# A change to a kernel

A Trainium2 kernel in raw Bass. Each change is traced through the code before it is run; then its result is given, and at the end why.

## The inputs

From the reference program:

~~~python
D_MODEL = 1024
BATCH = 1
SEQ = 256
DEPTH = 2
MOBA_HEADS = 8
HEAD_DIM = 64
MOBA_BLOCK = 256
MOBA_TOPK = 3
MOBA_Q_CHUNK = 16
MLA_HEADS = 8
MLA_Q_LORA = 384
MLA_KV_LORA = 256
MLA_NOPE = 64
MLA_ROPE = 32
MLA_V = 64
ROPE_THETA = 10000.0
DIFF_HEADS = 4
DIFF_QK = 64
DIFF_V = 2 * DIFF_QK
PLE_DIM = 256
Q_BLOCK = 128
NORM_EPS = 1e-5
NEG = -1e30
MOBA_W = MOBA_HEADS * HEAD_DIM
MLA_W = MLA_HEADS * MLA_V
DIFF_W = DIFF_HEADS * DIFF_V
DIFF_QK_W = DIFF_HEADS * 2 * DIFF_QK
IN_SIZES = (MOBA_W, MOBA_W, MOBA_W, MOBA_W,
            MLA_Q_LORA, MLA_KV_LORA, MLA_ROPE, MLA_W,
            DIFF_QK_W, DIFF_QK_W, DIFF_W, DIFF_W)
IN_WIDTH = sum(IN_SIZES)
N_BRANCH = 3
ALPHA = (2 * DEPTH) ** 0.25
BETA = (8 * DEPTH) ** -0.25
D_MIX = D_MODEL
GROUP_DIM = 64
W_A = D_MIX // 4
W_SSD = D_MIX // 2
W_CONF = D_MIX - W_A - W_SSD
A_CONV = 3
SSD_HEAD_DIM = 64
SSD_HEADS = W_SSD // SSD_HEAD_DIM
SSD_GROUPS = 2
SSD_STATE = 128
SSD_CONV = 4
SSD_CHUNK = 128
CONF_KERNEL = 31
def setup_inputs(seed=0):
    out = dict(first_inputs(seed))
    for name, value in second_inputs(seed + 1).items():
        if name != "x":
            out[name + "_2"] = value
    return out
def setup_inputs(seed=0):
    import zlib
    import numpy as np
    out = dict(_drawn_inputs(seed))
    spreads = {}
    factors = {'mla_q_norm_g': 8.0,
     'mla_kv_norm_g': 8.0,
     'diff_lambda': 2.862,
     'diff_subln_g': 8.0,
     'b_merge': 8.0,
     'conf_ln_g_2': 4.339,
     'conf_ln_b_2': 5.741,
     'norm_final_2': 8.107,
     'conv_ssd_b_2': 3.349,
     'ssd_norm_w_2': 3.432,
     'norm_ffn_2': 2.703}
    for name, (base, spread) in spreads.items():
        noise = np.random.default_rng([zlib.crc32(name.encode()), seed]).standard_normal(out[name].shape)
        drawn = base * np.exp(spread * noise) if base else spread * noise
        out[name] = __import__('jax').numpy.asarray(drawn.astype(out[name].dtype))
    for name, factor in factors.items():
        out[name] = (out[name] * factor).astype(out[name].dtype)
    return out
~~~

## The kernel

This version passes the check below. Parts that the changes do not touch are left out, as marked.

~~~python
from contextlib import ExitStack
import numpy as np
import concourse.bass as bass
from concourse import mybir
F32 = mybir.dt.float32
ACT = mybir.ActivationFunctionType
ALU = mybir.AluOpType
AX = mybir.AxisListType
P = 128
S = 256
TT = S // P
D = 1024
DT = D // P
LAYERS = 2
# ... lines 15 to 17 left out
MLA_D = HD + ROPE
# ... lines 19 to 29 left out
BANKS = 4
# ... lines 31 to 79 left out
    def at(self, turn, n):
        return turn * self.per + n
class Groups:
# ... lines 83 to 87 left out
    def index(self, name):
        return self.names.index(name)
# ... lines 90 to 93 left out
    def wait_full(self, eng, turn, name):
        eng.wait_ge(self.full.h, self.full.at(turn, self.index(name) + 1))
        return self.index(name) % BANKS
    def drained_by(self, name):
        return self.drained[self.owner[self.index(name)]].h
    def wait_drained(self, eng, turn, name):
        g = self.index(name)
        s = self.drained[self.owner[g]]
        eng.wait_ge(s.h, s.at(turn, self.nth(g)))
    def wait_bank(self, eng, turn, name):
        g = self.index(name)
        if g >= BANKS:
            self.wait_drained(eng, turn, self.names[g - BANKS])
# ... lines 107 to 155 left out
def build_kernel(nc, a, out):
    ctx = ExitStack()
    with ctx:
# ... lines 159 to 164 left out
        def signal(name, per=0):
            return Signal(sem(name), per)
        bank = [ctx.enter_context(nc.psum_tensor(f"bank{i}", [P, 512], F32)) for i in range(8)]
# ... lines 168 to 174 left out
        xT = sb("xT", [P, DT, S])
# ... lines 176 to 178 left out
        sq = sb("sq", [P, DT, S])
# ... lines 180 to 212 left out
        pleT, merged = aqk, dqk
        r1, ou = qb, kb
# ... lines 215 to 249 left out
        hh = sb_r("h_high", [P, DT, S], m3)
        hl = sb_r("h_low", [P, DT, S], m3)
        m3.close()
        htok = sb("htok", [P, TT, D], m2)
# ... lines 254 to 259 left out
        xgh = sb_r("gathered_high", [P, DT, P], m2)
        xgl = sb_r("gathered_low", [P, DT, P], m2)
# ... lines 262 to 274 left out
        h_part, hh_ready, hl_ready = (signal(n, 4) for n in ("h_tiles_ready", "h_high_ready", "h_low_ready"))
# ... lines 276 to 279 left out
        ones_set = sem("ones_set")
        x0_full, x0_taken = sem("x_transposed"), sem("x_taken")
        x_ready = signal("x_ready", DT)
# ... lines 283 to 285 left out
        dr_v = signal("drained_by_vector", sum(o == "v" for _, o in ORDER1))
        G1 = Groups([x for x in ORDER1 if x[0] not in STEPS], full, dr_a, dr_v)
# ... lines 288 to 297 left out
        halfb = signal("half_bias", 1)
        rope_q, kroped, kall = signal("q_roped", 4), signal("k_roped", 1), signal("k_rope_spread", 1)
        mgd = signal("merged", 8)
# ... lines 301 to 307 stand in the diff
        def slot_e(u):
            return (u + RING) % RING_E
        def expert_unit(u, cols, k):
            return ring_e[:, slot_e(u), 0:k * cols].rearrange("p (k n) -> p k n", n=cols)
        def views(b, n=2):
            return bank[b][:, :].rearrange("p (t s) -> p t s", t=n)
# ... lines 314 to 355 left out
        full2 = signal("group2_full", len(ORDER2))
        over_ready = signal("over_list_ready")
        @block.sync
        def _(sp):
            sp.dma_start(cst[:, :], a["cst"]).then_inc(cst_in, 16)
            sp.dma_start(sq[:, :, :].rearrange("p (t a) s -> p t (a s)", t=TT),
                         a["x"][0].rearrange("(t p) d -> p t d", p=P)).then_inc(x_in, 16)
            with sp.Fori(0, LAYERS) as layer:
                for u, (name, c0, cols, k) in enumerate(UNITS1):
                    s, n = slot_freed(KINDS1, u) if u >= RING else (w_free, u + 1)
                    sp.wait_ge(s.h, s.at(layer, n))
                    src = {"p": "p", "w_a": "w_branch_a", "w_b": "w_branch_b", "w_c": "w_branch_c",
                           "w_pg": "w_ple_gate", "w_uq": "mla_w_uq", "w_ukv": "mla_w_ukv"}.get(name, name)
                    dram = a[src][bass.ds(layer, 1), 0:k * P, c0:c0 + cols] if name != "p" else \
# ... lines 370 to 377 left out
            def at_step(first, n):
                return slice(first, first + n) if isinstance(first, int) else bass.ds(first, n)
# ... lines 380 to 420 left out
                             h[:, :, :].rearrange("p (t a) s -> p t (a s)", t=TT)[:, t, :]).then_inc(out_done, 16)
            sp.wait_ge(out_done, 16 * TT)
        d2a = signal("drained2_by_scalar", sum(o == "a" for _, o in ORDER2))
# ... lines 424 to 430 stand in the diff
        dtb_r = signal("dt_spread", 1)
        em_exp, em_r = signal("decay_exp", 4), signal("decay_cb", 4)
        cf_sum, cf_sq, cf_std, cf_half, cf_t, cf_done = (signal(n, 1) for n in (
# ... lines 434 to 436 left out
        x_up = signal("x_updated")
        pad0 = sem("pads_cleared")
        b1_end = (LAYERS + 1) * DT
# ... lines 440 to 453 left out
        nrm = {n: signal("final_" + n) for n in ("sq", "full", "eps", "std", "rstd", "h")}
        fin_full = signal("result_full")
        @block.tensor
        def _(pe):
# ... lines 458 to 464 left out
            def split_project(b, slot, lo_at, x, count, wait_x=None):
                wh, wl = (w[:, slot, :].rearrange("p (k n) -> p k n", n=S) for w in (whi, wlo))
                for t in range(2):
                    pe.wait_ge(lo_done.h, lo_at + t)
                    cols = slice(t * P, (t + 1) * P)
                    for kk in range(DT):
# ... lines 471 to 474 left out
                        ins = mm(views(b)[:, t, :], wl[:, kk, cols], x[0][:, kk, :], False, kk == DT - 1)
                    ins.then_inc((used if t == 0 else count).h, 1)
            def split_values(b, slot, lo_at, x, count):
                wh, wl = (w[:, slot, :].rearrange("p (k n) -> p k n", n=S) for w in (whi, wlo))
                pe.wait_ge(lo_done.h, lo_at + 1)
                for t in range(TT):
                    rows = slice(t * P, (t + 1) * P)
                    for kk in range(DT):
                        mm(views(b)[:, t, :], x[0][:, kk, rows], wh[:, kk, :], kk == 0, False)
                        mm(views(b)[:, t, :], x[1][:, kk, rows], wh[:, kk, :], False, False)
                        ins = mm(views(b)[:, t, :], x[0][:, kk, rows], wl[:, kk, :], False, kk == DT - 1)
# ... lines 486 to 488 left out
            xtok = sq[:, :, :].rearrange("p (t a) s -> p t (a s)", t=TT)
# ... lines 490 to 496 left out
            def layer_body(layer):
# ... lines 498 to 504 left out
                def take(cols, k):
                    u = turn_to("plain")
                    s = landed[u % RING]
                    pe.wait_ge(s.h, s.at(layer, 16 * (u // RING + 1)))
                    return unit_view(u % RING, cols, k)
                def take_split(name):
                    turn_to("split")
                    q = splits[0]
                    splits[0] += 1
                    assert SPLIT1[q] == name
# ... lines 515 to 524 stand in the diff
                def values(name, w, x, k):
                    b = begin(name)
                    for t in range(TT):
# ... lines 528 to 531 left out
                def scores(n):
# ... lines 533 to 536 left out
                    elif kind == "diff":
# ... lines 538 to 545 left out
                    def qk(m):
# ... lines 547 to 549 left out
                        part = slice(HD * (m % 2), HD * (m % 2) + HD)
# ... lines 551 to 586 left out
                def wait_x(pair):
                    pe.wait_ge(xl_ready.h, xl_ready.at(layer, pair + 1))
                for name, who in ORDER1:
# ... lines 590 to 625 left out
                    elif name[:2] == "pl":
                        j = int(name[2])
                        if j == 0:
                            w = take(1024, 2)
                            G1.wait_drained(pe, layer, "pt")
                        project(name, w[:, :, 256 * j:256 * j + 256], peT, 2)
                    elif name[:2] == "uq":
                        if name == "uq0":
                            pe.wait_ge(ms_done.h, ms_done.at(layer, 1))
                        project(name, take(192, 3), cn, 3, m=MLA_D)
                    elif name[:1] == "r":
                        if name == "rk":
                            G1.wait_drained(pe, layer, "mc2")
                            src, width = kr[0:MLA_D, :], S
                        else:
                            j = int(name[2])
                            G1.wait_drained(pe, layer, f"uq{j}")
                            src, width = qb[0:MLA_D, 2 * j:2 * j + 2, :], 2 * S
                        b = begin(name)
                        mm(bank[b][0:MLA_D, 0:width], cst[0:MLA_D, C_ROT:C_ROT + MLA_D], src,
                           True, True).then_inc(full.h, 1)
                    elif name[:2] == "kn":
                        j = int(name[2])
                        if j == 0:
                            w = take(1024, 2)
# ... lines 651 to 657 left out
                    elif name[:2] == "mv":
# ... lines 659 to 665 left out
                    elif name[:2] == "dn":
# ... lines 667 to 671 left out
                    elif name[:2] in ("ba", "bb", "bc"):
                        j, c = int(name[2]), "abc".index(name[1])
                        if j % 2 == 0:
                            w = take(512, 4)
                        if j == 0:
# ... lines 677 to 698 stand in the diff
                        split_project(begin(name), *take_split(name), wait_x if name == "aq0" else None)
                assert unit[0] == len(UNITS1)
            with pe.Fori(0, LAYERS) as layer:
# ... lines 702 to 713 left out
            def take(cols, k):
                u = turn_to("plain")
                unit_wait(pe, first_units + u)
                return unit_view(u % RING, cols, k)
            def take_split(count):
# ... lines 719 to 721 left out
                return q % 2, 2 * (first_splits + q) + 1, (hh, hl), count
            def wait_h(k):
                return lambda pair: pe.wait_ge(hl_ready.h, hl_ready.at(k, pair + 1))
            def mixer(m):
                def begin(name):
                    return G2.wait_bank(pe, m, name)
                def project(name, w, x, k=DT):
                    b = begin(name)
                    for t in range(2):
                        for kk in range(k):
# ... lines 732 to 747 stand in the diff
                        for t in range(TT):
                            for kk in range(DT):
                                ins = mm(bank[b][:, 8 * t:8 * t + 8], h[:, kk, t * P:(t + 1) * P],
                                         w[:, kk, :], kk == 0, kk == DT - 1)
                        ins.then_inc(full2.h, 1)
                    elif name == "acs":
# ... lines 754 to 758 left out
                        mm(bank[b][:, 8:16], cst[:, C_TRI:C_TRI + P], x[:, 1, :], False, True).then_inc(
                            full2.h, 1)
                    elif name[:3] == "acb":
# ... lines 762 to 769 left out
                        ins.then_inc(full2.h, 1)
                    elif name[:2] == "xt":
# ... lines 772 to 777 left out
                        ins.then_inc(full2.h, 1)
                    elif name[:2] == "cb":
# ... lines 780 to 784 left out
                        mm(bank[b][:, S:S + P], xc[:, 4 + g, P:S], xc[:, 6 + g, P:S], True, True).then_inc(full2.h, 1)
                    elif name in ("cm", "cv"):
# ... lines 787 to 789 left out
                        mean(name, gc if name == "cm" else sq, (0, 1) if name == "cm" else (4, 5), 0, KV_LORA).then_inc(full2.h, 1)
                    elif name[:2] == "ys":
                        j = int(name[2])
                        if j == 0:
                            G2.wait_drained(pe, m, "xt1")
                        pe.wait_ge(em_r.h, em_r.at(m, 2 * j + 2))
                        b = begin(name)
                        for hh in range(4 * j, 4 * j + 4):
                            dst = views(b)[HD * (hh % 2):HD * (hh % 2) + HD, (hh % 4) // 2, :]
                            mm(dst, xdt[:, 0, hh * HD:(hh + 1) * HD], em[:, hh, 0:S], True, False)
                            ins = mm(dst[:, P:S], xdt[:, 1, hh * HD:(hh + 1) * HD], em[:, hh, S:S + P], False, True)
                        ins.then_inc(full2.h, 1)
                    elif name == "gn":
                        pe.wait_ge(yz_sq.h, yz_sq.at(m, 1))
                        begin(name)
                        mean(name, sq, (0, 1), 0, KV_LORA)
                        mean(name, sq, (2, 3), 1, KV_LORA).then_inc(full2.h, 1)
                    elif name[:2] == "wo":
                        if name == "wo0":
                            G2.wait_drained(pe, m, "ab")
                            pe.wait_ge(yn_done.h, yn_done.at(m, 1))
                            pe.wait_ge(cf_done.h, cf_done.at(m, 1))
                        project(name, take(256, 8), cat)
# ... lines 813 to 820 stand in the diff
                    pe.wait_ge(nrm["h"].h, n - 1)
            def down(w, x):
                for kk in range(2):
                    for t in range(DT):
# ... lines 825 to 834 left out
            pe.wait_ge(hl_ready.h, hl_ready.at(1, 4))
            with pe.Fori(0, FD // 2) as jj:
                for u in range(6):
                    owed[0] = owed_by(ffn_at + u)
                    if u < 4:
                        q = len(SPLIT2) + u
                        split_project(u, q % 2, jj * 8 + (2 * (first_splits + q) + 1), (hh, hl), ff_full)
# ... lines 842 to 851 left out
            down(take(1024, 2), hf[:, 0]).then_inc(ff_down.h, 1)
            mixer(1)
            norm(2)
            w = take(8, 8)
            for t in range(TT):
                for kk in range(DT):
                    ins = mm(bank[1][:, 8 * t:8 * t + 8], h[:, kk, t * P:(t + 1) * P], w[:, kk, :],
                             kk == 0, kk == DT - 1)
# ... lines 860 to 973 left out
        def _(act):
            def fn(dst, src, func, **kw):
                return nc.scalar.activation(dst, src, func, **kw)
# ... lines 977 to 995 left out
            for b in range(4):
                act.wait_ge(x0_full, b + 1)
                copy(xT[:, 2 * b:2 * b + 2, :], views(b)).then_inc(x_ready.h, 2)
            def layer_body(layer):
                def drain(name, dst, scale=1.0, rows=slice(0, P)):
# ... lines 1001 to 1024 left out
                def gate_tanh(names, first):
                    for i, name in enumerate(names):
# ... lines 1027 to 1029 left out
                        fn(tmp[:, i, :], bank[b][:, :], ACT.Tanh, scale=0.5).then_inc(z_tanh.h, 1)
# ... lines 1031 to 1053 left out
                fn(lam[:, 0:2], lam[:, 0:2], ACT.Exp).then_inc(lame.h, 1)
# ... lines 1055 to 1069 left out
                for i, name in enumerate(("mc0", "mc1")):
                    b = G1.wait_full(act, layer, name)
                    copy(cq[:, 2 * i:2 * i + 2, :], views(b))
                    fn(gates[:, 2 * i:2 * i + 2, :], views(b), ACT.Square).then_inc(dr_a.h, 1)
# ... lines 1074 to 1077 left out
                fn(gates[:, 4, :], views(b)[:, 0, :], ACT.Square)
                copy(kr[HD:MLA_D, :], views(b)[HD:MLA_D, 1, :]).then_inc(dr_a.h, 1)
                G1.wait_drained(act, layer, "ms")
                fn(rstd[:, 0:2, :], rstd[:, 0:2, :], ACT.Sqrt).then_inc(ms_std.h, 1)
# ... lines 1082 to 1087 left out
                for j in range(4):
                    drain(f"uq{j}", qb[0:MLA_D, 2 * j:2 * j + 2, :], MLA_D ** -0.5, slice(0, MLA_D))
                for j in range(4):
                    drain(f"kn{j}", kb[0:HD, 2 * j:2 * j + 2, :], 1.0, slice(0, HD))
# ... lines 1092 to 1094 left out
                copy(kb[HD:MLA_D, :, :], kr[HD:MLA_D, :].unsqueeze(1).broadcast_to([ROPE, HEADS, S])).then_inc(
# ... lines 1096 to 1100 left out
                fn(gates[:, 0:4, :], y[:, 8:12, :], ACT.Square).then_inc(dn_sq.h, 1)
# ... lines 1102 to 1108 left out
                fn(rstd[:, :, :], rstd[:, :, :], ACT.Sqrt).then_inc(dn_std.h, 1)
# ... lines 1110 to 1121 left out
                for j in range(4):
                    b = G1.wait_full(act, layer, f"pg{j}")
                    if j >= 2:
                        act.wait_ge(r2_ready.h, r2_ready.at(layer, j - 1))
# ... lines 1126 to 1133 stand in the diff
                    act.wait_ge(normed.h, normed.at(layer, t + 1))
                    fn(xT[:, t, :], r1[:, t, :], ACT.Identity, bias=par[:, P_LB + t:P_LB + t + 1]).then_inc(
# ... lines 1136 to 1141 stand in the diff
            def after(m, name):
                i = m * (len(SPLIT2) + 2 * FD) + SPLIT2.index(name)
                def free(t):
                    if t == 0:
                        act.wait_ge(used.h, first_splits + i + 1)
                    else:
                        G2.wait_full(act, m, name)
                if i + 2 < len(split_at2):
                    split2(i + 2, free)
            def high_parts(k):
                for n in range(4):
# ... lines 1153 to 1163 stand in the diff
                b = G2.wait_full(act, m, "gg")
                fn(ta[:, 0], views(b), ACT.Tanh, scale=0.5).then_inc(d2a.h, 1)
                after(m, "gg")
                after(m, "gv")
                b = G2.wait_full(act, m, "ac")
# ... lines 1169 to 1172 left out
                for j in range(4):
                    b = G2.wait_full(act, m, f"xb{j}")
# ... lines 1175 to 1177 left out
                for j in range(4):
                    act.wait_ge(xc_half.h, xc_half.at(m, j + 1))
                    fn(xth[:, 2 * j:2 * j + 2, :], xc[:, 2 * j:2 * j + 2, :], ACT.Tanh).then_inc(xc_t.h, 1)
                act.wait_ge(dt_neg.h, dt_neg.at(m, 1))
                act.wait_ge(par2_in.h, par2_in.at(m, par2_in.per))
                fn(bc[:, 8:16], bc[:, 8:16], ACT.Exp)
                fn(dtt[:, 2, :], dtt[:, 1, :], ACT.Exp).then_inc(dte.h, 1)
                act.wait_ge(dt_w.h, dt_w.at(m, 1))
                fn(dtt[:, 4, :], dtt[:, 3, :], ACT.Ln).then_inc(dtl.h, 1)
                for j in range(2):
                    b = G2.wait_full(act, m, f"z{j}")
                    if j == 0:
                        G2.wait_drained(act, m, "gv")
                    fn(ta[:, j], views(b), ACT.Tanh, scale=0.5).then_inc(z_t.h, 1)
                for j in range(4):
                    G2.wait_drained(act, m, f"acb{j}")
                    fn(em[:, 2 * j:2 * j + 2, :], em[:, 2 * j:2 * j + 2, :], ACT.Exp).then_inc(em_exp.h, 1)
                for g in range(2):
                    b = G2.wait_full(act, m, f"cb{g}")
                    copy(cbm[:, g, :], bank[b][:, 0:384]).then_inc(d2a.h, 1)
                G2.wait_drained(act, m, "cm")
                fn(sq[:, 4:6, :], gc[:, :, :], ACT.Square).then_inc(cf_sq.h, 1)
                G2.wait_drained(act, m, "cv")
                fn(rs2[:, 1, :], rs2[:, 1, :], ACT.Sqrt).then_inc(cf_std.h, 1)
                act.wait_ge(yz_r.h, yz_r.at(m, 1))
                fn(sq[:, 0:4, :], cat[:, 2:6, :], ACT.Square).then_inc(yz_sq.h, 1)
                G2.wait_drained(act, m, "gn")
                fn(rs2[:, 2:4, :], rs2[:, 2:4, :], ACT.Sqrt).then_inc(yz_std.h, 1)
                act.wait_ge(cf_half.h, cf_half.at(m, 1))
                fn(yt[:, :, :], gc[:, :, :], ACT.Tanh).then_inc(cf_t.h, 1)
                if m == 0:
# ... lines 1209 to 1219 stand in the diff
                def free(t):
                    if t == 0:
                        act.wait_ge(used.h, jj * 4 + (first_splits + len(SPLIT2) + g + 1))
# ... lines 1223 to 1225 left out
            with act.Fori(0, FD // 2) as jj:
                for half in range(2):
                    act.wait_ge(ff_full.h, jj * 4 + (2 * half + 1))
                    fn(ta[:, half], views(2 * half), ACT.Tanh, scale=0.5).then_inc(ff_t.h, 1)
                    after_up(jj, 2 * half)
                    after_up(jj, 2 * half + 1)
            act.wait_ge(ff_full.h, 2 * FD - 1)
            fn(ta[:, 0], views(0), ACT.Tanh, scale=0.5).then_inc(ff_t.h, 1)
# ... lines 1234 to 1240 stand in the diff
            for n in range(4):
                act.wait_ge(htok_full.h, n + 1)
                copy(htok[:, n // 2, (n % 2) * 512:(n % 2) * 512 + 512], bank[4 + n][:, :]).then_inc(htok_ready.h, 1)
# ... lines 1244 to 1246 left out
            def tanh(turn, s):
                act.wait_ge(g_full.h, turn * HS + s + 1)
                fn(ta[:, 0], views(0), ACT.Tanh, scale=0.5).then_inc(mo_t.h, 1)
# ... lines 1250 to 1304 left out
        def _(dve):
            link_at = [0, 0]
            def tt_(dst, x, z, op):
                return nc.vector.tensor_tensor(dst, x, z, op)
# ... lines 1309 to 1319 left out
            def layer_body(layer):
                turn[0] = layer
                def drain(name, dst):
                    b = G1.wait_full(dve, layer, name)
                    nc.vector.tensor_copy(dst, views(b)).then_inc(dr_v.h, 1)
# ... lines 1325 to 1352 left out
                def silu2(name, i, k):
                    b = G1.wait_full(dve, layer, name)
                    dve.wait_ge(z_tanh.h, z_tanh.at(layer, k + 1))
                    stt(zs[:, 2 * k:2 * k + 2, :], tmp[:, i, :].rearrange("p (t s) -> p t s", t=2), 1.0,
                        views(b), ALU.add, ALU.mult).then_inc(dr_v.h, 1)
# ... lines 1358 to 1360 left out
                def x_low(i):
                    dve.wait_ge(xh_ready.h, xh_ready.at(layer, i + 1))
                    pair = slice(2 * i, 2 * i + 2)
                    tt_(xl[:, pair, :], xT[:, pair, :], xh[:, pair, :].bitcast(F32), ALU.subtract).then_inc(
                        xl_ready.h, 1)
                for i in range(4):
                    dve.wait_ge(x_ready.h, x_ready.at(layer, 2 * i + 2))
                    nc.vector.tensor_copy(xh[:, 2 * i:2 * i + 2, :], xT[:, 2 * i:2 * i + 2, :]).then_inc(
# ... lines 1369 to 1389 left out
                ts(rstd[:, 0:2, :], views(b), 1e-6, None, ALU.add).then_inc(dr_v.h, 1)
# ... lines 1391 to 1397 left out
                def rope(name, dst, j):
                    b = G1.wait_full(dve, layer, name)
                    n = 1 if name == "rk" else 2
                    r = slice(HD, MLA_D)
                    def table(c):
                        return cst[r, c:c + S].unsqueeze(1).broadcast_to([ROPE, n, S])
                    got = bank[b][r, 0:n * S].rearrange("p (t s) -> p t s", t=n)
                    turned = rot[r, j % 2, 0:n * S].rearrange("p (t s) -> p t s", t=n)
                    tt_(turned, got, table(C_SIN), ALU.mult).then_inc(dr_v.h, 1)
# ... lines 1407 to 1412 left out
                for t in range(TT):
                    b = G1.wait_full(dve, layer, f"mv{t}")
                    nc.vector.tensor_copy(mv[:, t, :], bank[b][:, :]).then_inc(dr_v.h, 1)
# ... lines 1416 to 1426 left out
                for j in range(2):
                    b = G1.wait_full(dve, layer, f"dn{j}")
                    ts(rstd[:, 2 * j:2 * j + 2, :], views(b), 1e-5, None, ALU.add).then_inc(dr_v.h, 1)
# ... lines 1430 to 1436 left out
                for c, br in enumerate("abc"):
                    for j in range(4):
# ... lines 1439 to 1441 left out
                        dst = merged[:, 2 * j:2 * j + 2, :]
                        if c == 0:
                            stt(dst, g, 1.0, views(b), ALU.add, ALU.mult).then_inc(dr_v.h, 1)
                            continue
                        u = tmp[:, j % 2, :].rearrange("p (t s) -> p t s", t=2)
                        stt(u, g, 1.0, views(b), ALU.add, ALU.mult).then_inc(dr_v.h, 1)
                        G1.wait_drained(dve, layer, f"b{br}{j}")
                        if c == 2:
                            dve.wait_ge(mgd.h, mgd.at(layer, j + 1))
                        tt_(dst, dst, u, ALU.add).then_inc(mgd.h, 1)
                for j in range(4):
                    G1.wait_drained(dve, layer, f"ou{j}")
                    stt(r1[:, 2 * j:2 * j + 2, :], xT[:, 2 * j:2 * j + 2, :], ALPHA, ou[:, 2 * j:2 * j + 2, :],
                        ALU.mult, ALU.add).then_inc(r_ready.h, 1)
                for j in range(4):
                    G1.wait_drained(dve, layer, f"pg{j}")
                    u = tmp[:, j % 2, :].rearrange("p (t s) -> p t s", t=2)
                    link(stt(u, u, 1.0, pleT[:, 2 * j:2 * j + 2, :], ALU.add, ALU.mult))
# ... lines 1460 to 1467 stand in the diff
                link(nc.vector.reciprocal(rstd[:, 0, :], rstd[:, 0, :]))
                for t in range(DT):
                    stt(r1[:, t, :], r1[:, t, :], par[:, P_LG + t:P_LG + t + 1], rstd[:, 0, :],
                        ALU.mult, ALU.mult).then_inc(normed.h, 1)
            dve.wait_ge(x0_full, 4)
            with dve.Fori(0, LAYERS) as layer:
# ... lines 1474 to 1485 stand in the diff
                dve.wait_ge(par2_in.h, par2_in.at(m, par2_in.per))
                for c0, c1 in ((Q_CS, Q_DS), (Q_CC, Q_CCB), (Q_CG, Q_CB + 2)):
# ... lines 1488 to 1491 left out
                dve.wait_ge(std_ready.h, std_ready.at(m, 1))
                link(nc.vector.reciprocal(rs2[:, 0, :], rs2[:, 0, :]))
                for t in range(DT):
                    ins = stt(h[:, t, :], xT[:, t, :], q2[:, Q_NM + t:Q_NM + t + 1], rs2[:, 0, :],
# ... lines 1496 to 1502 stand in the diff
                stt(gp[:, :, CONF_TAPS - 1:], ta[:, 0], 1.0, views(b), ALU.add, ALU.mult).then_inc(d2v.h, 1)
                G2.wait_drained(dve, m, "gv")
                def conv(dsts, srcs, cols, bias, k0, k1):
                    for k in range(k0, k1):
                        for dst, src, c, bb in zip(dsts, srcs, cols, bias):
                            x = src[:, k:k + S]
                            if k == 0 and bb is not None:
                                ins = ts(dst, x, q2[:, c:c + 1], q2[:, bb:bb + 1], ALU.mult, ALU.add)
                            elif k == 0:
# ... lines 1512 to 1522 left out
                G2.wait_drained(dve, m, "ac")
                tt_(ap_[:, :, A_TAPS - 1:], acs_b[:, :, :], views(b), ALU.mult).then_inc(d2v.h, 1)
                G2.wait_drained(dve, m, "ax")
# ... lines 1526 to 1529 left out
                for j in range(4):
                    G2.wait_drained(dve, m, f"xb{j}")
# ... lines 1532 to 1538 left out
                tt_(v2, bank[b][:, 0:16].rearrange("p (t e) -> p t e", t=TT),
                    bc[:, 0:8].unsqueeze(1).broadcast_to([P, TT, 8]), ALU.add).then_inc(d2v.h, 1)
                G2.wait_drained(dve, m, "dt")
# ... lines 1542 to 1554 left out
                stt(dtt[:, 7, :].rearrange("p (t e) -> p t e", t=TT),
                    dtt[:, 6, :].rearrange("p (t e) -> p t e", t=TT), -1.0,
                    bc[:, 8:16].unsqueeze(1).broadcast_to([P, TT, 8]), ALU.mult, ALU.mult).then_inc(dta.h, 1)
                dve.wait_ge(dta.h, dta.at(m, 1))
                nc.vector.tensor_copy(dtb[:, :, :, :].rearrange("p t e k -> p (t e) k"),
                                      dtt[:, 7, :].unsqueeze(2).broadcast_to([P, TT * 8, P])).then_inc(dtb_r.h, 1)
# ... lines 1561 to 1570 left out
                G2.wait_drained(dve, m, "acs")
                for j in range(4):
                    b = drain(f"acb{j}")
                    mask = cst[:, C_MASKT:C_MASKT + S]
                    for t in range(2):
                        e = 2 * j + t
                        stt(em[:, e, 0:S], views(b)[:, t, :], acs[:, 0, e:e + 1], mask, ALU.subtract, ALU.add)
                        ins = stt(em[:, e, S:384], views(b)[:, t, P:S], acs[:, 1, e:e + 1], mask[:, 0:P],
                                  ALU.subtract, ALU.add)
                    ins.then_inc(d2v.h, 1)
                for t in range(TT):
                    b = drain(f"xt{t}")
                    tt_(xdt[:, t, :].rearrange("p (e d) -> p e d", d=HD),
                        bank[b][:, :].rearrange("p (e d) -> p e d", d=HD),
                        dtt[:, 6, 8 * t:8 * t + 8].unsqueeze(2).broadcast_to([P, 8, HD]), ALU.mult).then_inc(d2v.h, 1)
                for j in range(4):
                    dve.wait_ge(em_exp.h, em_exp.at(m, j + 1))
                    G2.wait_drained(dve, m, f"cb{j // 2}")
                    tt_(em[:, 2 * j:2 * j + 2, :], em[:, 2 * j:2 * j + 2, :],
                        cbm[:, j // 2:j // 2 + 1, :].broadcast_to([P, 2, 384]), ALU.mult).then_inc(em_r.h, 1)
                b = drain("cm")
                tt_(gc[:, :, :], gc[:, :, :], views(b)[:, 0:1, :].broadcast_to([P, 2, S]), ALU.subtract).then_inc(d2v.h, 1)
# ... lines 1593 to 1601 left out
                G2.wait_drained(dve, m, "ys1")
# ... lines 1603 to 1621 left out
                for j in range(4):
                    b = drain(f"wo{j}")
                    tt_(xT[:, 2 * j:2 * j + 2, :], xT[:, 2 * j:2 * j + 2, :], views(b), ALU.add).then_inc(d2v.h, 1)
                G2.wait_drained(dve, m, "wo3")
# ... lines 1626 to 1629 left out
            def norm(n, dst, w):
                dve.wait_ge(nrm["full"].h, n)
                ts(rs2[:, 0, :], views(0)[:, 0, :], 1e-5, None, ALU.add).then_inc(nrm["eps"].h, 1)
                dve.wait_ge(nrm["std"].h, n)
                link(nc.vector.reciprocal(rs2[:, 0, :], rs2[:, 0, :]))
                for t in range(DT):
# ... lines 1636 to 1643 stand in the diff
                for j in range(4):
                    tt_(xT[:, 2 * j:2 * j + 2, :], xT[:, 2 * j:2 * j + 2, :], views(4 + j), ALU.add).then_inc(x_up.h, 1)
            mixer(0)
# ... lines 1647 to 1661 left out
            dve.wait_ge(x_up.h, 4)
            mixer(1)
            norm(2, h, Q_NF)
            def spread(x):
                return x.broadcast_to([P, TT, 8])
            desc = cst[:, C_DESC:C_DESC + 8].unsqueeze(1).broadcast_to([P, TT, 8])
            dve.wait_ge(rt_full.h, 1)
            link(nc.vector.tensor_copy(lg[:, :, 0, :], bank[1][:, 0:16].rearrange("p (t e) -> p t e", t=TT)))
            def choose(src, to, top):
                link(nc.vector.tensor_reduce(lg[:, :, 4, top:top + 1], lg[:, :, src, :], AX.X, ALU.max))
                link(tt_(lg[:, :, to, :], lg[:, :, src, :], spread(lg[:, :, 4, top:top + 1]), ALU.is_equal))
# ... lines 1673 to 1678 left out
            tt_(lg[:, :, 5, 0:1], lg[:, :, 4, 1:2], lg[:, :, 4, 0:1], ALU.subtract).then_inc(rt_top.h, 1)
# ... lines 1680 to 1691 left out
            slots = cst[:, C_IOTA:C_IOTA + P].unsqueeze(1).broadcast_to([P, TT, P])
            def pick_slots(turn, where, e):
                tt_(pick[:, :, :], slots, where[:, :, bass.ds(e, 1)].broadcast_to([P, TT, P]),
                    ALU.is_equal).then_inc(picked.h, 1)
                dve.wait_ge(picked.h, picked.at(turn, 1))
            def pick_gates(e):
                tt_(pickg[:, :, :], pick[:, :, :], gmat[:, :, bass.ds(e, 1)].broadcast_to([P, TT, P]),
# ... lines 1699 to 1720 left out
            def low(turn, q, s=0):
                u = [n for n, kind in enumerate(KINDS_E) if kind == "split"][q]
                for k in (0, 2):
                    dve.wait_ge(eh_done.h, turn * 56 + s * 8 + (2 * q + k // 2 + 1))
                    tt_(quarter(ewl[:, q % 2], k), quarter(ring_e[:, slot_e(u)], k),
                        quarter(ewh[:, q % 2], k).bitcast(F32), ALU.subtract).then_inc(ev_done.h, 1)
            def gathered_low(turn, half):
                dve.wait_ge(xg_ready.h, xg_ready.at(turn, half + 1))
                part = slice(4 * half, 4 * half + 4)
                tt_(xgl[:, part, :], views(5 + half, 4), xgh[:, part, :].bitcast(F32), ALU.subtract).then_inc(
                    xgl_ready.h, 1)
            def expert(turn, ahead=None):
# ... lines 1733 to 1751 left out
                nc.vector.tensor_copy(ye[:, 512:D], bank[4][:, :]).then_inc(ye_v.h, 1)
                if ahead is not None:
                    gathered_low(ahead, 1)
                for j, b in enumerate((0, 1, 2, 7)):
                    dve.wait_ge(comb_full.h, comb_full.at(turn, j + 1))
                    tt_(xT[:, 2 * j:2 * j + 2, :], xT[:, 2 * j:2 * j + 2, :], views(b), ALU.add).then_inc(comb.h, 1)
# ... lines 1758 to 1784 left out
        def _(pool):
            nc.gpsimd.memset(ones[:, 0], 1.0 / D).then_inc(ones_set, 1)
# ... lines 1787 to 1795 left out
            def low(slot, q_slot, hi_at):
                for t in range(2):
                    pool.wait_ge(hi_done.h, hi_at + t)
                    nc.gpsimd.tensor_tensor(half_of(wlo[:, q_slot, :], t), half_of(ring[:, slot, :], t),
                                            half_of(whi[:, q_slot, :], t).bitcast(F32), ALU.subtract).then_inc(
# ... lines 1801 to 1803 left out
            with pool.Fori(0, LAYERS) as layer:
                pool.wait_ge(x_ready.h, x_ready.at(layer, DT))
# ... lines 1806 to 1813 left out
            for m in range(LAYERS):
                if m == 0:
                    pool.wait_ge(x_ready.h, b1_end)
# ... lines 1817 to 1819 left out
                else:
                    pool.wait_ge(x_up.h, 4)
# ... lines 1822 to 1831 left out
            def low_e(turn, q, s=0):
                u = [n for n, kind in enumerate(KINDS_E) if kind == "split"][q]
                for k in (0, 2):
                    pool.wait_ge(eh_done.h, turn * 56 + s * 8 + (2 * q + k // 2 + 1))
                    nc.gpsimd.tensor_tensor(quarter(ewl[:, q % 2], k), quarter(ring_e[:, slot_e(u)], k),
                                            quarter(ewh[:, q % 2], k).bitcast(F32), ALU.subtract).then_inc(
# ... lines 1838 to 1888 left out
~~~

## The check

Each version is built for the chip and then run in the instruction-level simulator with its race detector on. The run must end, and the outputs must be finite and agree with the reference within bounds. A version can fail by a data race, a semaphore race, a deadlock, NaN or inf, wrong values, a read of memory that it has not written, or a refusal by the build. The simulator fills memory that was never written with NaN and refuses most reads of bytes that still belong to an earlier tile.

## Change 1, to the kernel above

~~~diff
--- before.py
+++ after.py
@@ -301,7 +301,8 @@
         r_ready = signal("r_ready", 4)
         r2_ready = signal("r_gated", 4)
         ln_sq, ln_std, normed = (signal(n, k) for n, k in (
-            ("ln_squares", 1), ("ln_std", 1), ("ln_scaled", DT)))
+            ("ln_squares", 4), ("ln_std", 1), ("ln_scaled", DT)))
+        centred = signal("ln_centred", 3)
         vlink = signal("vector_step", 34)
         def unit_view(slot, cols, k):
             return ring[:, slot, 0:k * cols].rearrange("p (k n) -> p k n", n=cols)
@@ -424,7 +425,7 @@
         d2v = signal("drained2_by_vector", sum(o == "v" for _, o in ORDER2))
         G2 = Groups(ORDER2, full2, d2a, d2v)
         par2_in = signal("mixer_params_landed", 16)
-        sq_ready, std_ready = signal("norm_squares", 1), signal("norm_std", 1)
+        sq_ready, std_ready = signal("norm_squares", 4), signal("norm_std", 1)
         xc_half, xc_t, xc_done = signal("xbc_conv", 4), signal("xbc_tanh", 4), signal("xbc_done", 4)
         z_t = signal("gate_z_tanh", 2)
         dte, dtl, dta = signal("dt_exp", 1), signal("dt_ln", 1), signal("dt_done", 1)
@@ -515,10 +516,12 @@
                     return q % 2, lo_done.at(layer, 2 * q + 1), (xh, xl), full
                 def begin(name):
                     return G1.wait_bank(pe, layer, name)
-                def project(name, w, x, k, m=P):
+                def project(name, w, x, k, m=P, wait_x=None):
                     b = begin(name)
                     for t in range(2):
                         for kk in range(k):
+                            if wait_x and t == 0 and kk % 2 == 0:
+                                wait_x(kk // 2)
                             ins = mm(views(b)[0:m, t, :], w[:, kk, t * m:(t + 1) * m], x[:, kk, :],
                                      kk == 0, kk == k - 1)
                     ins.then_inc(full.h, 1)
@@ -677,22 +680,18 @@
                             pe.wait_ge(gated.h, gated.at(layer, {"a": 1, "c": 2, "b": 3}[name[1]]))
                         project(name, w[:, :, 256 * (j % 2):256 * (j % 2) + 256], y[:, 4 * c:4 * c + 4, :], 4)
                     elif name[:2] == "ou":
-                        if name == "ou0":
-                            pe.wait_ge(mgd.h, mgd.at(layer, 8))
-                        project(name, take(256, 8), merged, 8)
+                        project(name, take(256, 8), merged, 8, wait_x=None if name != "ou0" else (
+                            lambda j: pe.wait_ge(mgd.h, mgd.at(layer, 5 + j))))
                     elif name[:2] == "pg":
-                        if name == "pg0":
-                            pe.wait_ge(r_ready.h, r_ready.at(layer, 4))
-                        project(name, take(256, 8), r1, 8)
+                        project(name, take(256, 8), r1, 8, wait_x=None if name != "pg0" else (
+                            lambda j: pe.wait_ge(r_ready.h, r_ready.at(layer, 1 + j))))
                     elif name in ("lm", "lv"):
-                        if name == "lm":
-                            pe.wait_ge(r2_ready.h, r2_ready.at(layer, 4))
-                        else:
-                            pe.wait_ge(ln_sq.h, ln_sq.at(layer, 1))
                         b = begin(name)
                         owed[0] = w_free if name == "lm" else None
-                        src = merged if name == "lm" else sq
+                        src, ready = (merged, r2_ready) if name == "lm" else (sq, ln_sq)
                         for kk in range(DT):
+                            if kk % 2 == 0:
+                                pe.wait_ge(ready.h, ready.at(layer, kk // 2 + 1))
                             ins = mm(views(b)[:, 0, :], ONES[D], src[:, kk, :], kk == 0, kk == DT - 1)
                         ins.then_inc(full.h, 1)
                     else:
@@ -732,16 +731,18 @@
                             ins = mm(views(b)[:, t, :], w[:, kk, t * P:(t + 1) * P], x[:, kk, :],
                                      kk == 0, kk == k - 1)
                     ins.then_inc(full2.h, 1)
-                def mean(name, src, tiles, t=0, width=D):
+                def mean(name, src, tiles, t=0, width=D, wait_x=None):
                     b = G2.index(name) % BANKS
                     for n, kk in enumerate(tiles):
+                        if wait_x and kk % 2 == 0:
+                            wait_x(kk // 2)
                         ins = mm(views(b)[:, t, :], ONES[width], src[:, kk, :], n == 0, n == len(tiles) - 1)
                     return ins
                 for name, _ in ORDER2:
                     if name == "ms":
-                        pe.wait_ge(sq_ready.h, sq_ready.at(m, 1))
                         begin(name)
-                        mean(name, sq, range(DT)).then_inc(full2.h, 1)
+                        mean(name, sq, range(DT), wait_x=lambda j: pe.wait_ge(
+                            sq_ready.h, sq_ready.at(m, j + 1))).then_inc(full2.h, 1)
                     elif name == "dt":
                         w = take(8, 8)
                         b = begin(name)
@@ -813,8 +814,9 @@
                     else:
                         split_project(begin(name), *take_split(full2), wait_h(2 * m) if name == "gg" else None)
             def norm(n):
-                pe.wait_ge(nrm["sq"].h, n)
                 for kk in range(DT):
+                    if kk % 2 == 0:
+                        pe.wait_ge(nrm["sq"].h, 4 * (n - 1) + kk // 2 + 1)
                     ins = mm(views(0)[:, 0, :], ONES[D], sq[:, kk, :], kk == 0, kk == DT - 1)
                 ins.then_inc(nrm["full"].h, 1)
                 if n > 1:
@@ -1126,8 +1128,12 @@
                     fn(tmp[:, j % 2, :], bank[b][:, :], ACT.Tanh, scale=0.5).then_inc(dr_a.h, 1)
                     if j >= 2:
                         after(f"mg{8 + j}")
-                G1.wait_drained(act, layer, "lm")
-                fn(sq[:, :, :], r1[:, :, :], ACT.Square).then_inc(ln_sq.h, 1)
+                for j in range(4):
+                    if j < 3:
+                        act.wait_ge(centred.h, centred.at(layer, j + 1))
+                    else:
+                        G1.wait_drained(act, layer, "lm")
+                    fn(sq[:, 2 * j:2 * j + 2, :], r1[:, 2 * j:2 * j + 2, :], ACT.Square).then_inc(ln_sq.h, 1)
                 G1.wait_drained(act, layer, "lv")
                 fn(rstd[:, 0, :], rstd[:, 0, :], ACT.Sqrt).then_inc(ln_std.h, 1)
                 for t in range(DT):
@@ -1136,6 +1142,8 @@
                         x_ready.h, 1)
             with act.Fori(0, LAYERS) as layer:
                 layer_body(layer)
+            def square(j):
+                return fn(sq[:, 2 * j:2 * j + 2, :], xT[:, 2 * j:2 * j + 2, :], ACT.Square)
             def split2(i, free, times=0, u=None):
                 n = first_units + (split_at2[i] if u is None else u)
                 split(n % RING, times + 16 * (n // RING + 1), i % 2, free)
@@ -1153,11 +1161,12 @@
                     act.wait_ge(h_part.h, h_part.at(k, n + 1))
                     copy(hh[:, 2 * n:2 * n + 2, :], h[:, 2 * n:2 * n + 2, :]).then_inc(hh_ready.h, 1)
             def mixer(m):
-                if m:
-                    act.wait_ge(x_up.h, 4)
-                else:
-                    act.wait_ge(x_ready.h, b1_end)
-                fn(sq[:, :, :], xT[:, :, :], ACT.Square).then_inc(sq_ready.h, 1)
+                for j in range(4):
+                    if m:
+                        act.wait_ge(x_up.h, j + 1)
+                    elif j == 0:
+                        act.wait_ge(x_ready.h, b1_end)
+                    square(j).then_inc(sq_ready.h, 1)
                 G2.wait_drained(act, m, "ms")
                 fn(rs2[:, 0, :], rs2[:, 0, :], ACT.Sqrt).then_inc(std_ready.h, 1)
                 high_parts(2 * m)
@@ -1209,11 +1218,13 @@
                     after(m, "z0")
                     after(m, "z1")
             def norm(n):
-                fn(sq[:, :, :], xT[:, :, :], ACT.Square).then_inc(nrm["sq"].h, 1)
+                for j in range(4):
+                    if n < 3:
+                        G2.wait_drained(act, n - 1, f"wo{j}")
+                    square(j).then_inc(nrm["sq"].h, 1)
                 act.wait_ge(nrm["eps"].h, n)
                 fn(rs2[:, 0, :], rs2[:, 0, :], ACT.Sqrt).then_inc(nrm["std"].h, 1)
             mixer(0)
-            G2.wait_drained(act, 0, "wo3")
             norm(1)
             high_parts(1)
             def after_up(jj, g):
@@ -1234,7 +1245,6 @@
             after_up(0, 2 * FD - 2)
             after_up(0, 2 * FD - 1)
             mixer(1)
-            G2.wait_drained(act, 1, "wo3")
             norm(2)
             act.wait_ge(rt_top.h, 1)
             fn(lg[:, :, 6, 0:1], lg[:, :, 5, 0:1], ACT.Exp).then_inc(rt_exp.h, 1)
@@ -1460,8 +1470,10 @@
                     stt(merged[:, 2 * j:2 * j + 2, :], u, 0.5, r1[:, 2 * j:2 * j + 2, :], ALU.mult, ALU.add).then_inc(
                         r2_ready.h, 1)
                 b = G1.wait_full(dve, layer, "lm")
-                tt_(r1[:, :, :], merged[:, :, :], views(b)[:, 0:1, :].broadcast_to([P, DT, S]),
-                    ALU.subtract).then_inc(dr_v.h, 1)
+                for j in range(4):
+                    pair = slice(2 * j, 2 * j + 2)
+                    tt_(r1[:, pair, :], merged[:, pair, :], views(b)[:, 0:1, :].broadcast_to([P, 2, S]),
+                        ALU.subtract).then_inc((centred if j < 3 else dr_v).h, 1)
                 b = G1.wait_full(dve, layer, "lv")
                 ts(rstd[:, 0, :], views(b)[:, 0, :], 1e-5, None, ALU.add).then_inc(dr_v.h, 1)
                 dve.wait_ge(ln_std.h, ln_std.at(layer, 1))
@@ -1474,12 +1486,11 @@
                 layer_body(layer)
             assert link_at[0] == vlink.per, f"vector steps of a layer: {link_at[0]}"
             turn[0], link_at[0] = LAYERS, 0
-            def low_parts(k):
-                for n in range(4):
-                    dve.wait_ge(hh_ready.h, hh_ready.at(k, n + 1))
-                    pair = slice(2 * n, 2 * n + 2)
-                    tt_(hl[:, pair, :], h[:, pair, :], hh[:, pair, :].bitcast(F32), ALU.subtract).then_inc(
-                        hl_ready.h, 1)
+            def low_part(k, n):
+                dve.wait_ge(hh_ready.h, hh_ready.at(k, n + 1))
+                pair = slice(2 * n, 2 * n + 2)
+                tt_(hl[:, pair, :], h[:, pair, :], hh[:, pair, :].bitcast(F32), ALU.subtract).then_inc(
+                    hl_ready.h, 1)
             def mixer(m):
                 def drain(name):
                     return G2.wait_full(dve, m, name)
@@ -1496,7 +1507,9 @@
                               ALU.mult, ALU.mult)
                     if t % 2:
                         ins.then_inc(h_part.h, 1)
-                low_parts(2 * m)
+                        if t > 1:
+                            low_part(2 * m, t // 2 - 1)
+                low_part(2 * m, 3)
                 dve.wait_ge(pad0, 3)
                 b = drain("gv")
                 G2.wait_drained(dve, m, "gg")
@@ -1636,8 +1649,10 @@
                     ins = stt(dst[:, t, :], xT[:, t, :], q2[:, w + t:w + t + 1], rs2[:, 0, :], ALU.mult, ALU.mult)
                     if n == 1 and t % 2:
                         ins.then_inc(h_part.h, 1)
+                        if t > 1:
+                            low_part(1, t // 2 - 1)
                 if n == 1:
-                    low_parts(1)
+                    low_part(1, 3)
                 else:
                     ins.then_inc(nrm["h"].h, 1)
             def add_sums():
~~~

### Trace

1. Diff inventory, in order.
- `ln_squares` goes to 4 per layer; `centred` is new, 3 per layer.
- `norm_squares` goes to 4 per mixer.
- `project` (group 1) gains `wait_x`. It is used by `ou0` on `mgd` 5..8 (buffer `merged`) and by `pg0` on `r_ready` 1..4 (buffer `r1`).
- `lm` and `lv` wait per pair on `r2_ready` and `ln_sq`.
- `mean` gains `wait_x`; `ms` waits on `sq_ready` 1..4.
- PE `norm(n)` waits on `nrm["sq"]` at 4(n-1)+1..4 and writes bank 0.
- ACT squares by pair in the layer, in `mixer` and in `norm`. The two `wait_drained(act, m, "wo3")` lines go, replaced by `wo{j}` for n < 3.
- DVE centres `r1` by pair. `low_parts` becomes `low_part`, interleaved with the `h` writes.

2. Does `ou0` read a pair of `merged` too early? DVE increments `mgd` to 1..4 for c=1 and 5..8 for c=2, in program order on a FIFO engine. Pair 0 waits for 5, pair 1 for 6, pair 3 for 8, all during t=0. The t=1 pass follows in PE order. Each threshold names the final write of its pair, and `begin` still waits for the bank. This closes.

3. `pg0`: `r_ready` becomes j+1 after the stt into `r1` pair j, and the PE waits for 1+j before kk=2j. With per=4, layer 1 expects 5..8. `take` now comes before these waits, but it waits on a weight landing, which does not need `r1`. No cycle is formed.

4. `lm`: before kk=0,2,4,6 it waits for `r2_ready` 1,2,3,4, which are the increments on the writes of `merged` pairs 0..3. `lv` does the same against `ln_sq`, which ACT now raises four times. Its bank is a neighbour of `lm`'s in a rotation of 4, so DVE still reading the `lm` bank is not disturbed if the two names are adjacent. ORDER1 itself is left out.

5. Centring: DVE raises `centred` for j=0,1,2 and `dr_v` for j=3. ACT waits for 1,2,3 and then for `lm` drained, so `dr_v` keeps one increment for `lm`. Can the later in-place stt on `r1` overtake ACT's reads? It follows `wait_full(dve, layer, "lv")`. The PE reaches that only after `ln_sq` 4, and so after all four squares. The chain also orders DVE's own writes before its reads.

6. Mixer squares: for m=0 the wait is `b1_end`, all of `xT`. For m=1, `x_up` j+1 matches the add into pair j, absolute values 1..4. `ms` writes bank 0. Those adds read banks 4..7, and DVE's FFN reads precede them in its queue. `sq_ready` at 4m+1..4m+4 matches its increments.

7. `low_part`: at t=1 `h_part` rises with no low part; at t=3 it rises and part 0 runs; t=5 gives part 1, t=7 part 2, then part 3. Part n needs `hh_ready` n+1, which needs `h_part` n+1, already raised. ACT enters `high_parts` straight after its square root. No deadlock. The subtraction reads `h` behind ACT's completion, which orders the same-engine write.

8. Norm counts: n=1 raises `nrm["sq"]` to 4, n=2 to 8, n=3 to 12; the PE waits for 1..4, 5..8, 9..12. For `sq` itself, ACT's overwrite of pair 0 follows `wo0` drained. That follows `wo0` full, which lies after the PE's `gn` and `cv` reads. The entry to norm 3 on ACT is in left-out lines.

9. Which waits went with the old form? ACT used to wait for `wo3` drained before the one square, so `pe.wait_ge(nrm["sq"].h, n)` also proved that DVE had finished reading every `wo` bank. Now the first PE wait, 4(n-1)+1, proves only that `wo0` is drained. The PE then issues `mm(views(0)[:, 0, :], ..., kk == 0, ...)` into bank 0. Which `wo` group lives there?

10. ORDER2 is left out, but its members follow from the branches and consumers: `ms` (1); the splits `gg gv ac ax ab` (5), `xb0..3` (4), `z0 z1` (2); `dt`, `acs` (2); `acb0..3` (4); `xt0 xt1` (2); `cb0 cb1` (2); `cm cv` (2); `ys0 ys1` (2); `gn` (1); `wo0..3` (4). The sum is 31. The split widths agree with the model: 2x256 for the conformer, 3x256 for the A branch, 1024 for xBC and 512 for z. Since the `wo` product needs all the branches, the `wo` groups are last: indices 27, 28, 29, 30. Modulo BANKS = 4 the banks are 3, 0, 1, 2. So `wo1` is in bank 0 and `wo0` is not.

11. Is the `wo1` drain ordered before the norm matmul by anything else? The PE's `begin("wo2")` waits on index 25, and `begin("wo3")` on index 26, which is `gn`. Neither is `wo1`. The weight landings that the PE waits for there do not depend on `wo1`'s drain. On the printed path, `mixer(1)` is followed directly by `norm(2)`: `nrm["sq"]` ≥ 5 needs ACT's `square(0)`, which needs `wo0` drained. The wait for 6, which would imply `wo1` drained, stands before kk=2, after the kk=0 and kk=1 matmuls have written bank 0.

12. Thus DVE's `tt_(xT[:, 2:4, :], ..., views(0), ALU.add)` for `wo1` and the PE's kk=0 write to columns 0..255 of bank 0 touch the same bytes with no ordering chain. In time DVE probably finishes first, since the PE must still run `wo2` and `wo3` after `wo1`. That is timing, not a semaphore. The Trainium skill's PSUM page says that a TensorE write and a VectorE read must be kept apart by bank and quadrant, and that the hardware does not arbitrate between them.

13. Could the same gap bite on banks 1 and 2? The norm writes only bank 0, so `wo2` and `wo3` are safe. Norm 3 has no `wo` group before it.

14. Weighing: the pairwise semaphores count correctly, no cycle appears, and values would probably be right on the likely schedule. The one fault is the missing order between the drain of `wo1` and the norm's first matmuls in bank 0, met first at norm 1 and again at norm 2. A detector that follows semaphore order should report it whatever the timing. The remaining doubt is the reconstructed length of ORDER2. The forecast is a data race on PSUM bank 0.

Verdict before the run: it fails with a data race (chance of passing: 14 in 100).

### Result

The version failed with a data race.

~~~text
PsumBankConflict: PSUM bank conflict (core 0): PE WRITE(bank0) and the earlier DVE READ(bank0) both use PSUM bank 0, partitions 0-31, and nothing orders them: the earlier instruction is DVE instruction #552 and engine PE is only synchronized with DVE instructions through #551.
Prior Instruction I-8481 : DVE TensorTensor wait:S[group2_full]>=29 out=[dt.float32@xT_set+512:[[2048, 128], [1, 512]]] in=[dt.float32@xT_set+512:[[2048, 128], [1, 512]], dt.float32@bank0_set:[[512, 128], [1, 512]]] op=AluOpType.add  update:S[drained2_by_vector]++1
Current Instruction I-4291 :  PE Matmult wait:S[final_sq]>=1 out=[dt.float32@bank0_set:[[512, 128], [1, 256]]] in=[dt.float32@sq_set:[[2048, 128], [1, 256]], dt.float32@ones_set:[[512, 128], [1, 128]]] start_tensor_calc=True stop_tensor_calc=False tile_size=(128, 128) tile_position=(0, 0) 
~~~

## Trying a fix

Steps 11 and 12 found this fault, and step 14 placed it first at norm 1. DVE instruction #552, waiting for `group2_full` 29, is `wo1`'s add from bank0; PE's matmul has only `final_sq` 1, which reaches DVE #551. The norm must supply `wo1`'s drain, for both mixers.

~~~diff
--- before.py
+++ after.py
@@ -815,4 +815,6 @@
                         split_project(begin(name), *take_split(full2), wait_h(2 * m) if name == "gg" else None)
             def norm(n):
+                if n < 3:
+                    G2.wait_drained(pe, n - 1, "wo1")
                 for kk in range(DT):
                     if kk % 2 == 0:
~~~

The PE now waits for DVE's `wo1` add before its first bank 0 write at norms 1 and 2, while the pairwise square waits remain. That drain depends only on `wo1` being full, already issued by the PE, so no cycle forms and no count changes. Norm 3 keeps its entry ordering, which likely rests on left-out lines. The remaining risk is a second race in the pairwise squares that the first report hid. Chance of passing: 88 in 100.

The patched version passed the check.

The passing run bears out the missing order on bank 0; the patched version was not run on a chip. The patch cures the fault. The overlap that it removes, of the norm's first two matmuls with `wo1`'s drain, was the fault itself. Waiting for `wo1` before ACT's `square(0)` would also order them, but would tie the square of pair 0 to an add that does not write that pair. "Depends only on `wo1` being full" is too narrow: DVE's in-order queue puts `wo0`'s add first.

## Why change 1 failed

The deciding rule is in the message: a TensorE write and an earlier VectorE read that use one PSUM bank and quadrant must be ordered, whatever the timing; the Trainium skill's PSUM page gives the chip's side, that the two must not coincide and that hardware does not arbitrate. Before the change, ACT's `G2.wait_drained(act, 0, "wo3")` ahead of its single square protected these lines.

A chip is exposed if DVE lags; change 1 was not run on one.

The trace in hindsight. The trace's forecast was right. Steps 9 to 11 decided it: the removed `wo3` wait, the bank arithmetic and the missing chain to the first norm matmul. Step 10 rested on a reconstruction of the left-out ORDER2; the message confirms its index for `wo1`. The conflict appeared at the first norm, as step 14 ranked it. ORDER1 in step 4 and the entry to norm 3 in step 8 stayed on left-out lines; the patched version keeps both and raises no fault there in the simulator. The trace named no second fault, and the run showed none.

To carry over. When one wait for the last group is split into waits per part, list every PSUM bank and buffer whose readers the old wait covered, and check that the next write into each still follows those readers, not just the producer of the write's input.
